# A change to a kernel

A Trainium2 kernel in raw Bass. Each change is traced through the code before it is run; then its result is given, and at the end why.

## The inputs

From the reference program:

~~~python
D_MODEL = 1024
BATCH = 1
SEQ = 256
DEPTH = 1
N_META = 16
EPS = 1e-6
SB_HEADS = 8
SB_HEAD_DIM = D_MODEL // 16
SB_WIDTH = SB_HEADS * SB_HEAD_DIM
SB_BLOCK = 128
GLA_HEADS = 4
GLA_DV = D_MODEL // 8
GLA_DK = GLA_DV // 2
GLA_WIDTH = GLA_HEADS * GLA_DV
GLA_KW = GLA_HEADS * GLA_DK
GLA_GATE_RANK = 16
GLA_TAU = 16.0
GLA_CHUNK = 64
MIX_WIDTH = SB_WIDTH + GLA_WIDTH
IN_SPLITS = [SB_WIDTH, SB_WIDTH, SB_WIDTH, GLA_KW, GLA_KW, GLA_WIDTH, GLA_WIDTH, GLA_GATE_RANK]
IN_COLS = sum(IN_SPLITS)
PEER_HEADS = 8
PEER_NKEYS = 128
PEER_TOPK = 16
PEER_QDIM = 128
PEER_HALF = PEER_QDIM // 2
N_EXPERTS = PEER_NKEYS * PEER_NKEYS
PEER_BLOCK = 256
N_HEADS = 8
HEAD_DIM = 128
ATTN_WIDTH = N_HEADS * HEAD_DIM
N_IDX_HEADS = 8
IDX_DIM = 64
TOPK_MAX = 256
CONV_WIDTH = D_MODEL
CONV_K = 3
D_FF = ((8 * D_MODEL // 3 + 255) // 256) * 256
Q_BLOCK = 128
IDX_SCALE = (N_IDX_HEADS ** -0.5) * (IDX_DIM ** -0.5)
PROJ_WIDTH = int(sum(_PROJ_SIZES))
_drawn_inputs = setup_inputs
def setup_inputs(seed=0):
    out = dict(first_inputs(seed))
    for name, value in second_inputs(seed + 1).items():
        if name != "x":
            out[name + "_2"] = value
    return out
def setup_inputs(seed=0):
    import zlib
    import numpy as np
    out = dict(_drawn_inputs(seed))
    spreads = {}
    factors = {'norm_ffn_g_2': 4.068, 'norm_final_g_2': 2.824}
    for name, (base, spread) in spreads.items():
        noise = np.random.default_rng([zlib.crc32(name.encode()), seed]).standard_normal(out[name].shape)
        drawn = base * np.exp(spread * noise) if base else spread * noise
        out[name] = __import__('jax').numpy.asarray(drawn.astype(out[name].dtype))
    for name, factor in factors.items():
        out[name] = (out[name] * factor).astype(out[name].dtype)
    return out
~~~

## The kernel

This version passes the check below. Parts that the changes do not touch are left out, as marked.

~~~python
import math
from contextlib import ExitStack
import numpy as np
import concourse.bass as bass
from concourse import mybir
F32 = mybir.dt.float32
F32R = mybir.dt.float32r
BF16 = mybir.dt.bfloat16
U32 = mybir.dt.uint32
ALU = mybir.AluOpType
ACT = mybir.ActivationFunctionType
AX = mybir.AxisListType
P = 128
D = 1024
C = D // P
META = 16
REAL = 256
T = META + REAL
# ... lines 19 to 29 left out
ROW = 2 * D
# ... lines 31 to 38 left out
D_FF = ((8 * D // 3 + 255) // 256) * 256
FF = D_FF // P
NEG = -(2.0 ** 100)
TAKEN = -(2.0 ** 127)
COLS = 128
BLOCK = 1024
RING = 4
LEAD = 2
def stages():
    counts = [("w_in_features", 16), ("w_in_values", 8), ("w_out", 8), ("w_peer_q", 8),
              ("w_in_2_features", 44),
              ("w_in_2_values", 8), ("w_in_2_gates", 16), ("w_conv_out_2", 8), ("w_attn_out_2", 8), ("w_out_2", 8),
              ("w_gate_up_2", 2 * D_FF // COLS), ("w_down_2", D_FF // COLS)]
# ... lines 52 to 56 left out
FIRST, COUNT, BLOCKS = stages()
# ... lines 58 to 67 left out
TILE0 = {}
_at = 0
for _name, _n in (("w_in_features", 16), ("w_in_values", 12), ("w_out", 8), ("w_peer_q", 8),
                  ("w_in_2_features", 44), ("w_in_2_values", 12),
                  ("w_in_2_gates", 16), ("w_conv_out_2", 8), ("w_attn_out_2", 8), ("w_out_2", 8), ("w_gate_up_2", 2 * FF)):
    TILE0[_name] = _at
    _at += _n
BANKS = 4
TILES = _at
BANK = [g % 2 if g < TILE0["w_out"] else g % BANKS for g in range(TILES)]
ORD = [BANK[:g].count(BANK[g]) for g in range(TILES)]
BEFORE = [[BANK[:g].count(bank) for bank in range(BANKS)] for g in range(TILES + 1)]
# ... lines 80 to 86 left out
def build(nc, stream, rows_dram, small_dram, keys_dram, kiwi_dram, gain_dram, x_dram, gain_rows_dram, meta_2_dram, out_dram):
    with ExitStack() as ctx:
        def sb(name, shape, dt=F32):
            return ctx.enter_context(nc.sbuf_tensor(name, shape, dt))
        def sem(name):
            return ctx.enter_context(nc.semaphore(name))
        ps = ctx.enter_context(nc.psum_tensor("ps", [P, 8, 512], F32))
        work = sb("work", [P, NKEYS * REAL])
        ring = sb("ring", [P, RING, BLOCK])
# ... lines 96 to 103 stand in the diff
        zeros = sb("zeros", [P, P])
        ident = sb("ident", [P, P])
        iota = sb("iota", [P, NKEYS])
        gain_rows = sb("gain_rows", [P, 2 * D])
        gain_f, gain_mix = gain_rows[:, 0:D], gain_rows[:, D:2 * D]
        meta_tok = sb("meta_tok", [META, D])
        x_meta_parts = sb("x_meta_parts", [P, C * PAIR], F32R)
        x_meta = x_meta_parts[:, :].rearrange("p (c r m) -> p c r m", c=C, r=2)
        spare = sb("spare", [P, 2 * T])
# ... lines 113 to 115 left out
        x_parts = {n: (tokens_of(x_hi, n), tokens_of(x_lo, n)) for n in (T, REAL)}
# ... lines 117 to 122 left out
        def carve(sizes, offsets=None):
            at, parts = 0, {}
            for name, n in sizes:
                parts[name] = work[:, at:at + n]
                if offsets is not None:
                    offsets[name] = at
                at += n
            assert at <= NKEYS * REAL, at
            return parts
        W = 3 * P
        one = carve([("feat", 16 * T), ("ones_t", T), ("vtok", 3 * D), ("kbd", 4 * P), ("vbd", 512),
# ... lines 134 to 161 left out
        sqh, rh = one["ke"], one["qall"][:, 0:2 * D].rearrange("p (k n) -> p k n", k=2)
# ... lines 163 to 171 left out
        for name, n in (("qp", PH * REAL), ("sc", CHAINS * 2 * NKEYS), ("v", 2 * TOPK), ("cand", SPREAD),
# ... lines 173 to 176 left out
                        ("diag", DIAGS * P), ("product", 2 * D), ("scaled", D), ("normed", D), ("stats", 24)):
# ... lines 178 to 184 left out
        two = carve([("feat2", 60 * T), ("v2", 3 * D), ("kidup", T), ("wi", 16), ("score", 2 * T),
# ... lines 186 to 189 left out
        feat2 = two["feat2"].rearrange("p (n t) -> p n t", n=60)
        v2 = two["v2"].rearrange("p (k n) -> p k n", k=3)
        score = two["score"].rearrange("p (t n) -> p t n", t=2)
        rel = two["rel"].rearrange("p (t n) -> p t n", t=2)
        selb = two["selb"].rearrange("p (t n) -> p t n", t=2)
        lm = two["lm"].rearrange("p (t n) -> p t n", t=2)
        pr = two["pr"].rearrange("p (t n) -> p t n", t=2)
        pT = two["pT"].rearrange("p (t n) -> p t n", t=2)
        ya = two["ya"].rearrange("p (c t) -> p c t", c=C)
# ... lines 199 to 207 stand in the diff
        sq_late = work[:, NKEYS * REAL - C * T:]
        landed = [sem(f"landed{i}") for i in range(RING)]
        block_begun, w_hi_ready, w_lo_ready = sem("block_begun"), sem("w_hi_ready"), sem("w_lo_ready")
        x_hi_ready, x_lo_ready = sem("x_hi_ready"), sem("x_lo_ready")
        keys_landed, kiwi_landed = sem("keys_landed"), sem("kiwi_landed")
        x_landed = [sem(f"x_landed{i}") for i in range(4)]
        small_landed, stored = sem("small_landed"), sem("stored")
        zeroed, consts = sem("zeroed"), sem("consts")
        vec_step, act_step, pool_step = sem("vec_step"), sem("act_step"), sem("pool_step")
        tile_ready = sem("tile_ready")
        tile_taken = [sem(f"tile_taken{i}") for i in range(BANKS)]
        squares_ready, folded, sum_ready, root_ready, normed = (
            sem(n) for n in ("squares_ready", "folded", "sum_ready", "root_ready", "normed"))
        glr_ready, glr_taken, gate_logits_ready, gate_biased, gate_soft = (
            sem(n) for n in ("glr_ready", "glr_taken", "gate_logits_ready", "gate_biased",
                             "gate_soft"))
        kbd_ready, z0_ready, z_ready, z_taken, soft_ready, sp_ready, s_ready, d_ready, a_ready = (
            sem(n) for n in ("kbd_ready", "z0_ready", "z_ready", "z_taken", "soft_ready", "sp_ready",
                             "s_ready", "d_ready", "a_ready"))
        vbd_ready, sb_out_ready, sb_mixed, pe_used_sp = (
            sem(n) for n in ("vbd_ready", "sb_out_ready", "sb_mixed", "pe_used_sp"))
        z0_taken, q_zeroed = sem("z0_taken"), sem("q_zeroed")
        k_wide, wide_ready, wide_taken, mix_hi, mix_lo = (
            sem(n) for n in ("k_wide", "wide_ready", "wide_taken", "mix_hi", "mix_lo"))
        head_sq, head_sum, head_logged, head_rooted = (
            sem(n) for n in ("head_sq", "head_sum", "head_logged", "head_rooted"))
        q_exp_in, q_exp, q_decayed, k_exp, k_decayed, k_used = (
            sem(n) for n in ("q_exp_in", "q_exp", "q_decayed", "k_exp", "k_decayed", "k_used"))
        gla_masked, gla_out_ready, silu_ready, gla_mixed = (
            sem(n) for n in ("gla_masked", "gla_out_ready", "silu_ready", "gla_mixed"))
        residual, meta_values_ready = sem("residual"), sem("meta_values_ready")
        key_scores_ready, key_scores_taken, tops_shifted, tops_exp, experts_chosen, gates_ready = (
            sem(n) for n in ("key_scores_ready", "key_scores_taken", "tops_shifted", "tops_exp",
                             "experts_chosen", "gates_ready"))
        row_landed = [sem(f"row_landed{i}") for i in range(ROWS)]
        row_used, dotted, diag_ready, x_turned = (
            sem(n) for n in ("row_used", "dotted", "diag_ready", "x_turned"))
        gains_landed = sem("gains_landed")
        tok_scaled, tok_rooted, tok_kept, tok_normed, tok_turned, kept_turned, tok_squared = (
            sem(n) for n in ("tok_scaled", "tok_rooted", "tok_kept", "tok_normed", "tok_turned", "kept_turned", "tok_squared"))
        early_hi, early_lo, xn_copied = sem("early_hi"), sem("early_lo"), sem("xn_copied")
        meta_hi, meta_lo = sem("meta_hi"), sem("meta_lo")
        kiwi_ready, kiwi_taken, idx_ready, idx_taken = (
            sem(n) for n in ("kiwi_ready", "kiwi_taken", "idx_ready", "idx_taken"))
        logits_ready, masked_ready, probs_ready, probs_scaled, probs_turned, turned_taken = (
            sem(n) for n in ("logits_ready", "masked_ready", "probs_ready", "probs_scaled",
                             "probs_turned", "turned_taken"))
        attn_ready, attn_taken, conv_ready, sigmoid_ready, conv_gated, mixed_ready = (
# ... lines 256 to 261 stand in the diff
        X_CONV, X_ATTN, X_MIXED, X_FFN = X_MIX + 1, X_MIX + 2, X_MIX + 3, X_MIX + 4
        HIDDEN0 = 2 * (X_FFN + 1)
        def split_hi(act, b, turn=None):
            if b >= BLOCKS:
                return
            t, k = (0, b % RING) if turn is None else (turn, b % RING)
            act.wait_ge(landed[k], t * 16 + 16 * (b // RING + 1))
            if turn is not None or b >= RING:
                act.wait_ge(block_begun, t * RING + (b - RING + 2))
            nc.scalar.activation(w_hi[:, k, :], ring[:, k, :], ACT.Copy).then_inc(w_hi_ready, 1)
        def split_lo(dve, b, turn=None):
            if b >= BLOCKS:
                return
            t, k = (0, b % RING) if turn is None else (turn, b % RING)
            dve.wait_ge(w_hi_ready, t * RING + (b + 1))
            nc.vector.tensor_tensor(w_lo[:, k, :], ring[:, k, :], w_hi[:, k, :].bitcast(F32),
                                    ALU.subtract).then_inc(w_lo_ready, 1)
        def operand_hi(act, n, src, ready, value, each=1, halves=(0, 1)):
            tokens = src.shape[2]
            for half in halves:
                if ready is not None:
                    act.wait_ge(ready, value + each * half)
                c = slice(4 * half, 4 * half + 4)
                nc.scalar.activation(x_parts[tokens][0][:, c, :], src[:, c, :], ACT.Copy).then_inc(x_hi_ready, 1)
        def operand_lo(dve, n, src, halves=(0, 1)):
            tokens = src.shape[2]
            for half in halves:
                dve.wait_ge(x_hi_ready, 2 * n + half + 1)
                c = slice(4 * half, 4 * half + 4)
                nc.vector.tensor_tensor(x_parts[tokens][1][:, c, :], src[:, c, :],
                                        x_parts[tokens][0][:, c, :].bitcast(F32),
                                        ALU.subtract).then_inc(x_lo_ready, 1)
        def bank_is_free(eng, g, turn=None):
            if turn is not None:
                eng.wait_ge(tile_taken[BANK[g]], turn + ORD[g])
            elif ORD[g]:
                eng.wait_ge(tile_taken[BANK[g]], ORD[g])
        def tile_is_taken(eng, g):
            eng.wait_ge(tile_taken[BANK[g]], ORD[g] + 1)
        def tiles_are_taken(eng, g):
            for bank in range(BANKS):
                if BEFORE[g][bank]:
                    eng.wait_ge(tile_taken[bank], BEFORE[g][bank])
        def norm_bank(k):
            return 2 if k == 2 else 7
        def bank_of(g):
            return ps[:, BANK[g], :]
        block = ctx.enter_context(nc.Block())
        @block.sync
        def _(sp):
# ... lines 312 to 320 left out
            with sp.Fori(1, BLOCKS // RING) as i:
# ... lines 322 to 327 left out
            for n in range(4):
                sp.wait_ge(out_ready, n + 1)
                part = slice(512 * n, 512 * n + 512)
                sp.dma_start(out_dram[:, part], ffa["out"][:, part]).then_inc(stored, 16)
            sp.wait_ge(stored, 64)
        @block.gpsimd
        def _(pool):
# ... lines 335 to 385 left out
            for n in range(C):
                tile_is_taken(pool, TILE0["w_conv_out_2"] + n)
                g.tensor_tensor(yco[:, n, :], yco[:, n, :], feat2[:, GB + n, META:],
# ... lines 389 to 391 left out
        @block.tensor
        def _(pe):
            mm = nc.tensor.matmul
            def norm(k, tokens):
                pe.wait_ge(folded, k + 1)
                mm(ps[:, norm_bank(k), 0:tokens], ones[:, 0:P], var[:, 0:tokens], start=True,
                   stop=True).then_inc(sum_ready, 1)
            def parts_ready(b, turn=0):
                pe.wait_ge(w_lo_ready, turn * RING + (b + 1))
            def column_block(b, g, tokens, turn=0, tile_turn=None, owed=False, operand=None, skip=0):
                parts_ready(b, turn)
                bank_is_free(pe, g, tile_turn)
                k, (xh, xl), out = b % RING, x_parts[tokens], bank_of(g)[:, 0:tokens - skip]
                products = [(c, part) for c in range(C) for part in ("hh", "hl")] + [(c, "lh") for c in range(C)]
                if operand is not None:
                    products = [(c, part) for part in ("hh", "lh", "hl") for c in range(C)]
                for n, (c, part) in enumerate(products):
                    w = w_lo if part == "lh" else w_hi
                    x = xl if part == "hl" else xh
                    if operand is not None and c % 4 == 0 and part != "lh":
                        pe.wait_ge(x_hi_ready if part == "hh" else x_lo_ready, 2 * operand + c // 4 + 1)
                    last = mm(out, w[:, k, c * P:(c + 1) * P], x[:, c, skip:], start=n == 0, stop=n == 3 * C - 1)
# ... lines 414 to 430 stand in the diff
                pe.wait_ge(meta_hi, layer)
                pe.wait_ge(meta_lo, layer)
                for n in range(COUNT[name] // 2):
                    b, g = FIRST[name] + 2 * n, TILE0[name] + 3 * n
                    k = b % RING
                    parts_ready(b + 1)
                    for j in range(3):
                        bank_is_free(pe, g + j)
                        out = bank_of(g + j)[:, 0:2 * COLS].rearrange("p (k n) -> p k n", k=2)
                        at = META + (j - 1) * P
                        for c in range(C):
                            hi = w_hi[:, k:k + 2, c * P:(c + 1) * P]
                            lo = w_lo[:, k:k + 2, c * P:(c + 1) * P]
                            if j == 0:
                                i = mm(out[0:PAIR], x_meta[:, c, :, :], hi, start=c == 0, stop=False)
                                if c == 0:
                                    i.then_inc(block_begun, 1)
                                last = mm(out[0:PAIR], x_meta[:, c, :, :], lo, start=False, stop=c == C - 1)
                                if c == 0 and n:
                                    last.then_inc(block_begun, 1)
                                continue
                            mm(out, xh[:, c, at:at + P], hi, start=c == 0, stop=False)
                            mm(out, xh[:, c, at:at + P], lo, start=False, stop=False)
                            last = mm(out, xl[:, c, at:at + P], hi, start=False, stop=c == C - 1)
                        last.then_inc(tile_ready, 1)
                        if between is not None:
# ... lines 457 to 465 left out
            def feature_block(n):
                column_block(n, n, T, operand=0 if n == 0 else None, skip=FEAT_SKIP[n])
# ... lines 468 to 509 left out
            def suffix_sums(h):
                pe.wait_ge(sp_ready, h + 1)
                if h < 8:
# ... lines 513 to 518 left out
                    mm(ps[:, 7, P:2 * P], ones[:, 0:P], s[:, 2 * P:W], start=False, stop=True,
                       skip_group_check=True).then_inc(s_ready, 1)
# ... lines 521 to 527 left out
            def meta_values(half):
                tile_is_taken(pe, TILE0["w_in_values"] + (6, 9)[half])
# ... lines 530 to 599 left out
            b0, g0 = FIRST["w_out"], TILE0["w_out"]
            mh, ml = x_parts[REAL]
            def mix_pass(k, step):
# ... lines 603 to 606 left out
                for c in ((4, 5, 6, 7), (0, 1), (2, 3))[step]:
                    for w, x in ((w_hi, mh), (w_hi, ml), (w_lo, mh)):
                        last = mm(out, w[:, slot, c * P:(c + 1) * P], x[:, c, :], start=step == 0 and first is None,
                                  stop=step == 2 and c == 3 and w is w_lo)
                        if step == 0 and k == 0 and c == 4 and w is w_hi:
                            last.then_inc(block_begun, 1)
                        first = last if first is None else first
                if step == 2:
                    if k:
                        first.then_inc(block_begun, 1)
                    last.then_inc(tile_ready, 1)
# ... lines 618 to 647 left out
            b0, g0 = FIRST["w_peer_q"], TILE0["w_peer_q"]
# ... lines 649 to 658 left out
            def open_rows(t):
                for c in range(C):
                    mm(ps[:, Y_BANK[t] + c // 4, P * (c % 4):P * (c % 4) + P],
                       res[:, c, META + P * t:META + P * t + P], ident[:, :], start=c % 4 == 0, stop=False,
                       skip_group_check=True)
# ... lines 664 to 704 left out
            def open_sums(chunks):
                for c in chunks:
                    tile_is_taken(pe, TILE0["w_out_2"] + c)
                    for t in range(2):
                        mm(ps[:, 4 + 2 * t + c // 4, P * (c % 4):P * (c % 4) + P],
                           res[:, c, META + P * t:META + P * t + P], ident[:, :], start=c % 4 == 0, stop=True,
                           skip_group_check=True)
            def row_tile(b, t, turn=0, n=0):
                parts_ready(b, turn)
                pe.wait_ge(x_lo_ready, turn * RING + (n + 1))
# ... lines 715 to 717 left out
                for x, w in ((x_hi, w_hi), (x_hi, w_lo), (x_lo, w_hi)):
                    for j in range(2):
                        last = mm(ps[:, 4 + 2 * t + j, :], x[:, at:at + P], w[:, k, 512 * j:512 * j + 512],
                                  start=False, stop=True, skip_group_check=True)
                        first = last if first is None else first
# ... lines 723 to 727 left out
            b0, g0 = FIRST["w_in_2_features"], TILE0["w_in_2_features"]
            for n in range(4):
                column_block(b0 + n, g0 + n, T, operand=X_MIX if n == 0 else None, skip=SKIP_2[n])
# ... lines 731 to 743 left out
            for n in range(16):
                t, h = n // 8, n % 8
                if n % 2 == 0:
                    column_block(b0 + 4 + n // 2, g0 + 4 + n // 2, T, skip=SKIP_2[4 + n // 2])
                if n == 0:
                    tiles_are_taken(pe, g0 + 4)
# ... lines 750 to 754 left out
                mm(ps[:, 4 + n % 2, 0:seen], feat2[rows, QI + h // 2, META + P * t:META + P * t + P],
                   two["kidup"][rows, 0:seen], start=True, stop=True).then_inc(idx_ready, 1)
            for n in range(3, 11, 2):
                with pe.Fori(n, n + 2) as i:
                    for k in range(RING):
                        column_block(b0 + k, g0 + k, T, i, i, skip=SKIP_2[n * RING])
            value_blocks("w_in_2_values")
            def attention_scores(n):
# ... lines 763 to 766 left out
                mm(ps[:, 4, 0:seen], feat2[:, QF + h, META + P * t:META + P * t + P],
                   feat2[:, KF + h, 0:seen], start=True, stop=True).then_inc(logits_ready, 1)
# ... lines 769 to 788 left out
                for c in range(t + 1):
                    last = mm(o, v2[:, 1 + c, cols], pT[:, n % 2, P * (c + 1):P * (c + 2)], start=False,
                              stop=c == t)
                last.then_inc(attn_ready, 1)
            b0, g0 = FIRST["w_in_2_gates"], TILE0["w_in_2_gates"]
            pe.wait_ge(idx_taken, 16)
# ... lines 795 to 801 stand in the diff
                if n == 0:
                    tiles_are_taken(pe, g0)
                if n >= 2:
                    attention_values(n - 2)
                if 1 <= n < 17:
                    attention_turn(n - 1)
                if n < 15:
                    attention_scores(n + 1)
            for n in range(2, 8):
                column_block(FIRST["w_conv_out_2"] + n, TILE0["w_conv_out_2"] + n, REAL)
            columns("w_attn_out_2", REAL, X_ATTN)
            columns("w_out_2", REAL, X_MIXED)
# ... lines 814 to 820 stand in the diff
                    first, _ = row_tile(b0 + k, 0, i, HIDDEN0 + k)
                    first.then_inc(block_begun, 1)
                    row_tile(b0 + k, 1, i, HIDDEN0 + k)
            for t in range(2):
                for k in range(turns * RING, FF):
                    _, last = row_tile(b0 + k, t, 0, HIDDEN0 + k)
                last.then_inc(down_ready, 1)
        @block.scalar
        def _(act):
# ... lines 830 to 838 left out
            def root(k):
# ... lines 840 to 842 left out
                link(a(rstd[:, 0:n], ps[:, norm_bank(k), 0:n], ACT.Ln, scale=1.0 / D, bias=eps[:, 0:1]))
                a(rstd[:, 0:n], rstd[:, 0:n], ACT.Exp, scale=-0.5).then_inc(root_ready, 1)
            def take(g, out, tokens, turn=0, rows=P):
                act.wait_ge(tile_ready, turn + g + 1)
                a(out, bank_of(g)[0:rows, 0:tokens], ACT.Copy).then_inc(tile_taken[BANK[g]], 1)
            def ahead(b, turn=None):
                split_hi(act, b + LEAD, turn)
            def value_tiles(name, out):
                for n in range(COUNT[name] // 2):
                    ahead(FIRST[name] + 2 * n)
                    ahead(FIRST[name] + 2 * n + 1)
                    for j in range(n % 2, 3, 2):
                        rows = P if j else PAIR
                        take(TILE0[name] + 3 * n + j, out[0:rows, j, 2 * COLS * n:2 * COLS * (n + 1)], 2 * COLS, rows=rows)
# ... lines 857 to 863 left out
            def take_feature(n):
                take(n, feat[:, FEAT_AT[n], FEAT_SKIP[n]:], T - FEAT_SKIP[n])
# ... lines 866 to 941 left out
            def mixed_hi(c, ready, at):
                act.wait_ge(ready, at)
                a(x_parts[REAL][0][:, c, :], mix[:, c, :], ACT.Copy).then_inc(mix_hi, 1)
            for s in range(16):
# ... lines 946 to 962 left out
                if s == 12:
                    head_squares(two_banks(sqh), ps[:, 2:4, :], gla_out_ready, 1)
                    tiles_are_taken(act, 16)
                    a(sil, feat[:, 12:16, META:], ACT.Silu).then_inc(silu_ready, 1)
# ... lines 967 to 970 left out
            act.wait_ge(tile_ready, TILE0["w_out"])
# ... lines 972 to 1036 left out
            def turned_part(half, tokens):
                n = tokens.stop - tokens.start
# ... lines 1039 to 1041 left out
            def part_hi(at, half, tokens, signal):
                src, c = turned_part(half, tokens)
                act.wait_ge(tok_turned, at)
                a(x_parts[T][0][:, c, tokens], src, ACT.Copy).then_inc(signal, 1)
            def part_copy(half, tokens, signal, at):
                act.wait_ge(signal, at)
                src, c = turned_part(half, tokens)
                a(xn_late[:, c, tokens], src, ACT.Copy).then_inc(xn_copied, 1)
# ... lines 1050 to 1083 left out
            for half in range(2):
                part_hi(4 + half, half, slice(META + P, T), x_hi_ready)
            b0, g0 = FIRST["w_in_2_features"], TILE0["w_in_2_features"]
            ahead(b0)
            for half in range(2):
                part_copy(half, slice(META + P, T), x_lo_ready, 2 * X_MIX + half + 1)
# ... lines 1090 to 1092 left out
            for n in range(4):
                if n > 1:
                    ahead(b0 + n)
                take(g0 + n, feat2[:, n, SKIP_2[n]:], T - SKIP_2[n])
# ... lines 1097 to 1100 left out
            for n in range(4, 12):
                if n > 4:
                    ahead(b0 + n)
                take(g0 + n, feat2[:, n, SKIP_2[n]:], T - SKIP_2[n])
            for n in range(3, 11, 2):
                with act.Fori(n, n + 2) as i:
                    for k in range(RING):
                        ahead(b0 + k, i)
                        skip = SKIP_2[n * RING]
                        take(g0 + k, feat2[:, i * RING + k, skip:], T - skip, i * RING)
# ... lines 1111 to 1130 left out
                a(ya[:, 4 * q:4 * q + 4, P * t:P * t + P],
                  ps[:, 6 + n % 2, :].rearrange("p (h m) -> p h m", h=4), ACT.Copy).then_inc(attn_taken, 1)
            for n in range(18):
                if n < 16:
                    ahead(FIRST["w_in_2_gates"] + n)
                else:
# ... lines 1137 to 1145 stand in the diff
                if 1 <= n < 17:
                    turned(n - 1)
                if n >= 2 and (n - 2) % 4 == 3:
                    outputs((n - 2) // 4)
            for n in range(2, 8):
# ... lines 1151 to 1156 stand in the diff
            for n in range(8):
                ahead(FIRST["w_attn_out_2"] + n)
            act.wait_ge(tile_ready, TILE0["w_out_2"])
            operand_hi(act, X_MIXED, ya, mixed_ready, 1)
            for n in range(8):
                ahead(FIRST["w_out_2"] + n)
                if n % 2:
                    tile_is_taken(act, TILE0["w_out_2"] + n - 1)
                    tile_is_taken(act, TILE0["w_out_2"] + n)
                    square(res[:, :, META:], sq_r, n // 2)
            root(2)
            operand_hi(act, X_FFN, tokens_of(sq_late, REAL), normed, 2 * 2 + 1)
            b0, g0 = FIRST["w_gate_up_2"], TILE0["w_gate_up_2"]
            def gate_tiles(turn=None):
                t = 0 if turn is None else turn
                for k in range(RING):
# ... lines 1173 to 1182 stand in the diff
                gate_tiles(i)
            def row_operand(src, b, turn=None):
                ahead(b, turn)
# ... lines 1186 to 1191 stand in the diff
                for k in range(RING):
                    row_operand(hidden[:, i * RING + k, :], b0 + k, i)
            for n in range(FF // RING * RING, FF):
                row_operand(hidden[:, n, :], b0 + n)
            for t in range(2):
                act.wait_ge(down_ready, t + 1)
                a(final_sq[:, t, :, :], ps[:, 4 + 2 * t:6 + 2 * t, :], ACT.Square,
                  accum_out=final_sum[:, t:t + 1]).then_inc(final_step, 1)
                act.wait_ge(final_step, 2 * t + 1)
                a(final_rstd[:, t:t + 1], final_sum[:, t:t + 1], ACT.Ln, scale=1.0 / D,
# ... lines 1202 to 1204 left out
        @block.vector
        def _(dve):
# ... lines 1207 to 1212 left out
            tt, ts, stt = v.tensor_tensor, v.tensor_scalar, v.scalar_tensor_tensor
            def fold(k, sq, piece):
                n = T if k == 0 else REAL
                dve.wait_ge(squares_ready, 4 * k + piece + 1)
                if piece:
                    link(tt(sq[:, 0:2, :], sq[:, 0:2, :], sq[:, 2 * piece:2 * piece + 2, :], ALU.add))
                if piece == 3:
                    tt(var[:, 0:n], sq[:, 0, :], sq[:, 1, :], ALU.add).then_inc(folded, 1)
                    dve.wait_ge(folded, k + 1)
            def norm(k, src, gain, dst, sq=None):
                n = T if k == 0 else REAL
                at = SMALL[gain][0]
                for piece in range(4):
                    if sq is not None:
                        fold(k, sq, piece)
                for half in range(2):
                    c = slice(4 * half, 4 * half + 4)
                    link(tt(dst[:, c, :], src[:, c, :], small[:, at + 4 * half:at + 4 * half + 4].unsqueeze(2)
                            .broadcast_to([P, 4, n]), ALU.mult))
                dve.wait_ge(root_ready, k + 1)
                for half in range(2):
                    c = slice(4 * half, 4 * half + 4)
                    tt(dst[:, c, :], dst[:, c, :], rstd[:, 0:n].unsqueeze(1).broadcast_to([P, 4, n]),
                       ALU.mult).then_inc(normed, 1)
            def take(g, out, tokens, turn=0, rows=P):
                dve.wait_ge(tile_ready, turn + g + 1)
                v.tensor_copy(out, bank_of(g)[0:rows, 0:tokens]).then_inc(tile_taken[BANK[g]], 1)
            def ahead(b, turn=None):
                split_lo(dve, b + LEAD, turn)
            def value_tiles(name, out):
                for n in range(COUNT[name] // 2):
                    ahead(FIRST[name] + 2 * n)
                    ahead(FIRST[name] + 2 * n + 1)
                    for j in range(1 - n % 2, 3, 2):
                        rows = P if j else PAIR
                        take(TILE0[name] + 3 * n + j, out[0:rows, j, 2 * COLS * n:2 * COLS * (n + 1)], 2 * COLS, rows=rows)
# ... lines 1249 to 1257 left out
            tt(x_meta[:, :, 1, :], tokens_of(sq1, T)[:, :, 0:META], x_meta[:, :, 0, :].bitcast(F32),
               ALU.subtract).then_inc(meta_lo, 1)
            ahead(-1)
            def take_feature(n):
                take(n, feat[:, FEAT_AT[n], FEAT_SKIP[n]:], T - FEAT_SKIP[n])
            def gate_bias():
                dve.wait_ge(gate_logits_ready, 1)
                bg = SMALL["b_gate"][0]
                for j in range(2):
                    ts(gx[:, j, :], ps[:, 4 + j, 0:T], small[:, bg + j:bg + j + 1], None,
                       ALU.add).then_inc(gate_biased, 1)
            def cumulate():
                dve.wait_ge(gate_soft, 1)
                link(stt(gx, gx, 0.0, gl, ALU.min, ALU.subtract))
                for j in range(2):
                    link(v.tensor_tensor_scan(gl[:, j, :], one["ones_t"], gx[:, j, :], 0.0, ALU.mult, ALU.add))
                link(ts(bcum, gl, 1.0 / GLA_TAU, None, ALU.mult))
                ts(nbc, bcum[:, :, META - 1:META + P:P], -1.0, None, ALU.mult)
                for j in range(2):
                    grp = bcum[:, j, META:].rearrange("p (i s) -> p i s", s=SUB)
                    link(tt(dq[:, j, :].rearrange("p (i s) -> p i s", s=SUB), grp,
                            grp[:, :, SUB // 2 - 1:SUB // 2].broadcast_to([P, SUBS, SUB]), ALU.subtract))
                ts(dq, dq, -CLAMP, CLAMP, ALU.max, ALU.min).then_inc(q_exp_in, 1)
            def decayed_queries():
# ... lines 1282 to 1293 left out
                for r in (1, 0):
                    tt(km[:, :, r, :], km[:, :, 0, :], feat[:, 10:12, 0:META], ALU.mult).then_inc(k_wide, 1)
                tt(kx, kx, feat[:, 10:12, META:META + P], ALU.mult).then_inc(k_wide, 1)
# ... lines 1297 to 1336 left out
            def scaled(n):
                if n < 8:
                    dve.wait_ge(z_ready, n + 1)
                    stt(zm[:, n, :], ps[:, 5, 0:W], SB_DIM ** -0.5, one["hide"], ALU.mult,
                        ALU.add).then_inc(z_taken, 1)
# ... lines 1342 to 1344 left out
            def softplus(n, cols):
# ... lines 1346 to 1348 left out
                stt(sp_[:, n % 2, 0:cols], zm[:, n, 0:cols], 0.0, soft[:, n % 2, 0:cols], ALU.max,
                    ALU.add).then_inc(sp_ready, 1)
            def log_weight(n, cols):
                dve.wait_ge(s_ready, n + 1)
                bank = 4 if n == 8 else 7
                tt(zm[:, n, 0:cols], zm[:, n, 0:cols], ps[:, bank, 0:cols], ALU.subtract).then_inc(d_ready, 1)
            def meta_value_blocks(half):
                cols = slice(256 * half, 256 * half + 256)
                dve.wait_ge(meta_values_ready, half + 1)
                tt(one["vbd"][:, cols], ps[:, 5, cols], one["bdm"][:, cols], ALU.mult).then_inc(vbd_ready, 1)
# ... lines 1359 to 1416 left out
            def add_tiles(name, norm_id, sq, done=0):
                for n in range(8):
# ... lines 1419 to 1421 left out
                    dve.wait_ge(tile_ready, g + 1)
                    tt(res[:, n, META:], res[:, n, META:], bank_of(g)[:, 0:REAL], ALU.add).then_inc(
# ... lines 1424 to 1447 left out
            def route_step(c, step):
# ... lines 1449 to 1501 left out
                else:
                    stt(expert[:, TOPK * c:TOPK * c + TOPK], R["i1"], float(NKEYS), R["i2"], ALU.mult,
                        ALU.add).then_inc(experts_chosen, 1)
# ... lines 1505 to 1560 left out
            def part_lo(half, tokens, ready, at, signal):
# ... lines 1562 to 1566 left out
                tt(x_parts[T][1][:, c, tokens], src, x_parts[T][0][:, c, tokens].bitcast(F32),
# ... lines 1568 to 1572 left out
            for n in range(SLOTS):
# ... lines 1574 to 1601 left out
                elif k == 34:
                    dve.wait_ge(meta_hi, 2)
                    tt(x_meta[:, :, 1, :], xn_late[:, :, 0:META], x_meta[:, :, 0, :].bitcast(F32),
# ... lines 1605 to 1608 left out
            b0, g0 = FIRST["w_in_2_features"], TILE0["w_in_2_features"]
            for half in range(2):
                part_lo(half, slice(META + P, T), x_hi_ready, 2 * X_MIX + half + 1, x_lo_ready)
# ... lines 1612 to 1620 left out
            for t in range(2):
                seen = META + P * (t + 1)
                for h in range(IDX_HEADS):
# ... lines 1624 to 1631 left out
                    if h:
                        link(tt(score[:, t, 0:seen], score[:, t, 0:seen], out, ALU.add))
                part = score[:, t, P * t:seen]
                link(tt(part, part, two["vis"], ALU.add))
            top8 = two["top8"]
            b = b0 + 12
            for t in range(2):
# ... lines 1639 to 1649 left out
                link(tt(part, part, two["vis"], ALU.add))
            at = SMALL["conv"][0]
            u = feat2[:, CU:CU + 8, :]
            for c in range(C):
                ahead(b)
                b += 1
                if c == 0:
                    tiles_are_taken(dve, g0 + CB + 8)
                w = [small[:, at + C * k + c:at + C * k + c + 1] for k in range(CONV_K)]
                link(tt(u[:, c, SKIP_2[CU]:], u[:, c, SKIP_2[CU]:], feat2[:, CC + c, SKIP_2[CU]:], ALU.mult))
                link(ts(yc[:, c, :], u[:, c, META:], w[2], None, ALU.mult))
                for k in (1, 0):
                    off = META - (CONV_K - 1) + k
                    link(stt(yc[:, c, :], u[:, c, off:off + REAL], w[k], yc[:, c, :], ALU.mult, ALU.add))
                i = tt(yc[:, c, :], yc[:, c, :], feat2[:, CB + c, META:], ALU.mult)
                link(i) if c < C - 1 else i.then_inc(conv_ready, 1)
# ... lines 1666 to 1671 stand in the diff
                seen = META + P * (t + 1)
                dve.wait_ge(logits_ready, n + 1)
                if n >= 2:
                    dve.wait_ge(probs_ready, n - 1)
                m = lm[:, n % 2, 0:seen]
                link(stt(m, ps[:, 4, 0:seen], HEAD_DIM ** -0.5, selb[:, t, 0:seen], ALU.mult, ALU.add))
                link(v.tensor_reduce(stat[:, n:n + 1], m, AX.X, ALU.max))
# ... lines 1679 to 1681 left out
                dve.wait_ge(probs_ready, n + 1)
                link(v.reciprocal(stat[:, 48 + n:49 + n], stat[:, 32 + n:33 + n]))
                link(ts(pr[:, n % 2, 0:META], pr[:, n % 2, META:PAIR], stat[:, 48 + n:49 + n], None, ALU.mult))
                m = pr[:, n % 2, META:META + seen]
                ts(m, m, stat[:, 48 + n:49 + n], None, ALU.mult).then_inc(probs_scaled, 1)
            mask_logits(0)
# ... lines 1688 to 1693 stand in the diff
            for n in range(8):
                ahead(FIRST["w_conv_out_2"] + n)
            operand_lo(dve, X_ATTN, ya)
            dve.wait_ge(sigmoid_ready, 1)
            for n in range(8):
                ahead(FIRST["w_attn_out_2"] + n)
                g = TILE0["w_attn_out_2"] + n
                dve.wait_ge(tile_ready, g + 1)
                gated = tt(yc[:, n, :], bank_of(g)[:, 0:REAL], feat2[:, GA + n, META:], ALU.mult)
                gated.then_inc(tile_taken[BANK[g]], 1)
                dve.wait_ge(tile_taken[BANK[g]], ORD[g] + 1)
                dve.wait_ge(conv_gated, n + 1)
                i = tt(ya[:, n, :], yc[:, n, :], yco[:, n, :], ALU.add)
                if n % 4 == 3:
                    i.then_inc(mixed_ready, 1)
            operand_lo(dve, X_MIXED, ya)
            add_tiles("w_out_2", 2, tokens_of(sq_late, REAL))
# ... lines 1711 to 1725 stand in the diff
                part = slice(k * REAL, (k + 1) * REAL)
                tt(x_lo[:, part], src, x_hi[:, part].bitcast(F32), ALU.subtract).then_inc(x_lo_ready, 1)
                ahead(b, turn)
            b0 = FIRST["w_down_2"]
            with dve.Fori(0, FF // RING) as i:
                for k in range(RING):
                    row_operand(hidden[:, i * RING + k, :], HIDDEN0 + k, b0 + k, i)
            for n in range(FF // RING * RING, FF):
                row_operand(hidden[:, n, :], HIDDEN0 + n, b0 + n)
            dve.wait_ge(gain_landed, 16)
            for t in range(2):
                dve.wait_ge(final_rooted, t + 1)
                for j in range(2):
                    part = slice(512 * j, 512 * j + 512)
                    stt(out_tok[:, t, part], ps[:, 4 + 2 * t + j, :], final_rstd[:, t:t + 1], ffa["gain"][:, part],
# ... lines 1741 to 1746 left out
def kernel(**inputs):
# ... lines 1748 to 1755 left out
    gate = a["w_gate_2"][0].reshape(D, FF // 2, 1, 2 * COLS)
    up = a["w_up_2"][0].reshape(D, FF // 2, 1, 2 * COLS)
    gate_up = np.concatenate([gate, up], axis=2).reshape(D, 2 * D_FF)
    stream = np.concatenate([
# ... lines 1760 to 1766 left out
        columns_to_blocks(a["w_conv_out_2"][0]),
# ... lines 1768 to 1787 left out
    tokens = np.concatenate([a["meta_tokens"], a["x"][0]])
    arrays = {"stream": stream, "rows": np.concatenate([a["expert_u"][0], a["expert_v"][0]], axis=1), "small": np.ascontiguousarray(small),
              "keys": np.ascontiguousarray(keys.reshape(P, -1)),
              "kiwi": np.ascontiguousarray(features(np.concatenate([ki, ki, wi], axis=1))),
              "gain": np.ascontiguousarray(np.broadcast_to(a["norm_final_g_2"], (P, D))),
              "gain_rows": np.ascontiguousarray(np.broadcast_to(
                  np.concatenate([a["norm_f_g"], a["norm_mix_g_2"][0]]), (P, 2 * D))),
              "meta_2": a["meta_tokens_2"],
              "tokens": np.ascontiguousarray(features(tokens.T))}
# ... lines 1797 to 1800 left out
    build(nc, dram["stream"], dram["rows"], dram["small"], dram["keys"], dram["kiwi"], dram["gain"], dram["tokens"], dram["gain_rows"], dram["meta_2"], out)
    r = run_bass_kernel_spmd(nc, [{f"in_{k}": v for k, v in arrays.items()}], core_ids=[0])
    got = r.results[0]["out_dram"]
    return np.ascontiguousarray(got.reshape(P, 2, D).transpose(1, 0, 2)).reshape(1, REAL, D)
~~~

## The check

Each version is built for the chip and then run in the instruction-level simulator with its race detector on. The run must end, and the outputs must be finite and agree with the reference within bounds. A version can fail by a data race, a semaphore race, a deadlock, NaN or inf, wrong values, a read of memory that it has not written, or a refusal by the build. The simulator fills memory that was never written with NaN and refuses most reads of bytes that still belong to an earlier tile.

## Change 1, to the kernel above

~~~diff
--- before.py
+++ after.py
@@ -96,8 +96,8 @@
         res = sb("res", [P, C, T])
         w_hi = sb("w_hi", [P, RING, BLOCK], F32R)
         w_lo = sb("w_lo", [P, RING, BLOCK], F32R)
-        x_hi = sb("x_hi", [P, C * T], F32R)
-        x_lo = sb("x_lo", [P, C * T], F32R)
+        x_pair = sb("x_pair", [P, 2, C * T], F32R)
+        x_hi, x_lo = x_pair[:, 0, :], x_pair[:, 1, :]
         small = sb("small", [P, SMALL_COLS])
         ones = sb("ones", [P, P])
         eps = sb("eps", [P, 1])
@@ -199,9 +199,10 @@
         yc = two["yc"].rearrange("p (c t) -> p c t", c=C)
         yco = two["yco"].rearrange("p (c t) -> p c t", c=C)
         QI, CU, CC, CB, KF, QF, GA, GB = 0, *range(4, 60, 8)
-        ffa = carve([("ffa", FF * REAL), ("sg", 2 * REAL), ("out", 2 * D), ("gain", D), ("final_sq", 2 * D), ("final", 4)])
+        ffa = carve([("ffa", FF * REAL), ("sg", 2 * REAL), ("up", 2 * REAL), ("out", 2 * D), ("gain", D), ("final_sq", 2 * D), ("final", 4)])
         hidden = ffa["ffa"].rearrange("p (n t) -> p n t", n=FF)
         sg = ffa["sg"].rearrange("p (n t) -> p n t", n=2)
+        up = ffa["up"].rearrange("p (n t) -> p n t", n=2)
         out_tok = ffa["out"].rearrange("p (t n) -> p t n", t=2)
         final_sq = ffa["final_sq"].rearrange("p (t j n) -> p t j n", t=2, j=2)
         final_sum, final_rstd = ffa["final"][:, 0:2], ffa["final"][:, 2:4]
@@ -256,6 +257,7 @@
             sem(n) for n in ("attn_ready", "attn_taken", "conv_ready", "sigmoid_ready", "conv_gated",
                              "mixed_ready"))
         vis_ready = sem("vis_ready")
+        gate_silu, hidden_ready = sem("gate_silu"), sem("hidden_ready")
         gain_landed, down_ready, final_step, final_rooted, out_ready = (
             sem(n) for n in ("gain_landed", "down_ready", "final_step", "final_rooted", "out_ready"))
         X_MIX = 2
@@ -414,17 +416,35 @@
                     if n == 0 or n == 1 and owed:
                         last.then_inc(block_begun, 1)
                 last.then_inc(tile_ready, 1)
-            def columns(name, tokens, operand, owed=False):
+            def paired_block(b, g, tokens, turn=0, tile_turn=None, owed=False, operand=None, skip=0):
+                parts_ready(b, turn)
+                bank_is_free(pe, g, tile_turn)
+                k, out = b % RING, bank_of(g)
+                xh, pair = x_parts[tokens][0], x_pair[:, :, 0:C * tokens].rearrange("p r (c t) -> p r c t", c=C)
+                for c in range(C):
+                    if operand is not None and c % 4 == 0:
+                        pe.wait_ge(x_hi_ready, 2 * operand + c // 4 + 1)
+                        pe.wait_ge(x_lo_ready, 2 * operand + c // 4 + 1)
+                    last = mm(out, w_hi[:, k, c * P:(c + 1) * P], pair[:, :, c, skip:], start=c == 0, stop=False,
+                              skip_group_check=True)
+                    if c == 0:
+                        last.then_inc(block_begun, 1)
+                    last = mm(out[:, REAL:2 * REAL], w_lo[:, k, c * P:(c + 1) * P], xh[:, c, skip:], start=False,
+                              stop=c == C - 1, skip_group_check=True)
+                    if c == 0 and owed:
+                        last.then_inc(block_begun, 1)
+                last.then_inc(tile_ready, 1)
+            def columns(name, tokens, operand, owed=False, block=column_block):
                 b0, g0, n = FIRST[name], TILE0[name], COUNT[name]
                 looped = n // RING if n > 4 * RING else 0
                 if looped:
                     for k in range(RING):
-                        column_block(b0 + k, g0 + k, tokens, operand=operand if k == 0 else None)
+                        block(b0 + k, g0 + k, tokens, operand=operand if k == 0 else None)
                     with pe.Fori(1, looped) as i:
                         for k in range(RING):
-                            column_block(b0 + k, g0 + k, tokens, i, i)
+                            block(b0 + k, g0 + k, tokens, i, i)
                 for k in range(looped * RING, n):
-                    column_block(b0 + k, g0 + k, tokens, owed=owed and k == 0, operand=operand if k == 0 else None)
+                    block(b0 + k, g0 + k, tokens, owed=owed and k == 0, operand=operand if k == 0 else None)
             def value_blocks(name, between=None):
                 xh, xl = x_parts[T]
                 layer = 1 if name == "w_in_values" else 2
@@ -795,7 +815,7 @@
             attention_scores(0)
             for n in range(18):
                 if n < 16:
-                    column_block(b0 + n, g0 + n, T, owed=n == 0, skip=META)
+                    paired_block(b0 + n, g0 + n, T, owed=n == 0, skip=META)
                 else:
                     column_block(FIRST["w_conv_out_2"] + n - 16, TILE0["w_conv_out_2"] + n - 16, REAL,
                                  operand=X_CONV if n == 16 else None)
@@ -814,7 +834,7 @@
             open_sums(range(0, 6))
             norm(2, REAL)
             open_sums(range(6, 8))
-            columns("w_gate_up_2", REAL, X_FFN)
+            columns("w_gate_up_2", REAL, X_FFN, block=paired_block)
             b0, turns = FIRST["w_down_2"], FF // RING
             with pe.Fori(0, turns) as i:
                 for k in range(RING):
@@ -1137,9 +1157,9 @@
                     ahead(FIRST["w_conv_out_2"] + n - 16)
                 if n < 16:
                     probs(n)
-                    take(TILE0["w_in_2_gates"] + n, feat2[:, GA + n, META:], REAL)
                 if n == 15:
                     act.wait_ge(conv_ready, 1)
+                    act.wait_ge(tile_ready, TILE0["w_conv_out_2"])
                     operand_hi(act, X_CONV, yc, None, 0)
                 if n > 15:
                     take(TILE0["w_conv_out_2"] + n - 16, yco[:, n - 16, :], REAL)
@@ -1151,6 +1171,7 @@
                 ahead(FIRST["w_conv_out_2"] + n)
                 take(TILE0["w_conv_out_2"] + n, yco[:, n, :], REAL)
                 if n == 2:
+                    tiles_are_taken(act, TILE0["w_conv_out_2"])
                     a(feat2[:, GA:GA + 16, META:], feat2[:, GA:GA + 16, META:], ACT.Sigmoid).then_inc(sigmoid_ready, 1)
             tiles_are_taken(act, TILE0["w_attn_out_2"])
             operand_hi(act, X_ATTN, ya, None, 0)
@@ -1173,10 +1194,8 @@
                     ahead(b0 + k, t)
                     if k < 2:
                         g = g0 + k
-                        act.wait_ge(tile_ready, t * RING + (g + 1))
-                        if turn is not None:
-                            act.wait_ge(tile_taken[BANK[g + 2]], t + ORD[g + 2])
-                        a(sg[:, k, :], bank_of(g)[:, 0:REAL], ACT.Silu).then_inc(tile_taken[BANK[g]], 1)
+                        act.wait_ge(tile_taken[BANK[g]], t + (ORD[g] + 1))
+                        a(sg[:, k, :], sg[:, k, :], ACT.Silu).then_inc(gate_silu, 1)
             act.dma_start(ffa["gain"], gain_dram).then_inc(gain_landed, 16)
             gate_tiles()
             with act.Fori(1, FF // 2) as i:
@@ -1186,6 +1205,7 @@
                 k = b % RING
                 a(x_hi[:, k * REAL:(k + 1) * REAL], src, ACT.Copy).then_inc(x_hi_ready, 1)
             tiles_are_taken(act, g0 + 2 * FF)
+            act.wait_ge(hidden_ready, FF)
             nc.scalar.preload_act_table_set("natural_log_exp_and_others")
             b0 = FIRST["w_down_2"]
             with act.Fori(0, FF // RING) as i:
@@ -1666,6 +1686,9 @@
             for n in range(b, b0 + COUNT["w_in_2_features"]):
                 ahead(n)
             value_tiles("w_in_2_values", v2)
+            def take_pair(g, out, turn=0):
+                dve.wait_ge(tile_ready, turn + g + 1)
+                return v.tensor_reduce(out, bank_of(g).rearrange("p (r t) -> p t r", r=2), AX.X, ALU.add)
             stat = two["stat"]
             def mask_logits(n):
                 t = n // 8
@@ -1688,6 +1711,8 @@
             for n in range(16):
                 ahead(FIRST["w_in_2_gates"] + n)
                 scale_probs(n)
+                take_pair(TILE0["w_in_2_gates"] + n, feat2[:, GA + n, META:]).then_inc(
+                    tile_taken[BANK[TILE0["w_in_2_gates"] + n]], 1)
                 if n < 15:
                     mask_logits(n + 1)
             operand_lo(dve, X_CONV, yc)
@@ -1711,15 +1736,23 @@
             norm(2, res[:, :, META:], "norm_ffn", tokens_of(sq_late, REAL))
             operand_lo(dve, X_FFN, tokens_of(sq_late, REAL))
             b0, g0 = FIRST["w_gate_up_2"], TILE0["w_gate_up_2"]
-            with dve.Fori(0, FF // 2) as i:
+            def hidden_tiles(turn=None):
+                i = 0 if turn is None else turn
                 for k in range(RING):
                     ahead(b0 + k, i)
-                    if k > 1:
-                        g = g0 + k
-                        dve.wait_ge(tile_taken[BANK[g - 2]], i + (ORD[g - 2] + 1))
-                        dve.wait_ge(tile_ready, i * RING + (g + 1))
-                        tt(hidden[:, i * 2 + (k - 2), :], bank_of(g)[:, 0:REAL], sg[:, k - 2, :],
-                           ALU.mult).then_inc(tile_taken[BANK[g]], 1)
+                    g = g0 + k
+                    if k < 2:
+                        if turn is not None:
+                            dve.wait_ge(hidden_ready, i * 2 + (k - 1))
+                        take_pair(g, sg[:, k, :], i * RING).then_inc(tile_taken[BANK[g]], 1)
+                        continue
+                    take_pair(g, up[:, k - 2, :], i * RING).then_inc(tile_taken[BANK[g]], 1)
+                    dve.wait_ge(tile_taken[BANK[g]], i + (ORD[g] + 1))
+                    dve.wait_ge(gate_silu, i * 2 + (k - 1))
+                    tt(hidden[:, i * 2 + (k - 2), :], up[:, k - 2, :], sg[:, k - 2, :], ALU.mult).then_inc(hidden_ready, 1)
+            hidden_tiles()
+            with dve.Fori(1, FF // 2) as i:
+                hidden_tiles(i)
             def row_operand(src, n, b, turn=None):
                 k, t = b % RING, 0 if turn is None else turn
                 dve.wait_ge(x_hi_ready, t * RING + (n + 1))
~~~

### Trace

1. Hunks in order:
   - `x_hi` and `x_lo` become halves of one tensor, `x_pair`.
   - `ffa` gains `up` (512 columns), so `out`, `gain`, `final_sq` and `final` shift.
   - Semaphores `gate_silu` and `hidden_ready` are added.
   - `paired_block` is added, and `columns` takes a block function.
   - The gates and `w_gate_up_2` use `paired_block`.
   - ACT loses its gate `take`. It gains a `tile_ready` wait before X_CONV and a `tiles_are_taken` before the sigmoid.
   - ACT's silu works in place on `sg` and counts `gate_silu`. ACT waits `hidden_ready` before the row operands.
   - DVE gains `take_pair`, uses it in the gates, and `hidden_tiles` replaces its gate_up loop.

2. `x_pair` has the same bytes in total as the two old tensors. `tokens_of` already receives views such as `sq_late`, a slice of `work`, so a view is acceptable. `pair` is `x_pair[:, :, 0:C*tokens]` split as (c t), with row step C*T = 2176 elements. For tokens T, `x_pair[:, :, 0:2176]` with skip 16 leaves 256 tokens. For REAL it takes 0:2048 and 256 tokens. Both match the layouts that `x_parts` gives column blocks.

3. Arithmetic of `paired_block`. The first product streams 2 x 256 = 512 columns, one full 2 KiB bank: w_hi·x_hi in 0:256 and w_hi·x_lo in 256:512. The second adds w_lo·x_hi into 256:512. At c=0 `start` clears the whole bank and sets bits on all 512 columns, so the `start=False` product adds. The Trainium skill's PSUM page gives this clearing rule and the 512-column limit. After c=7 the halves sum to hh+hl+lh, the old three products. Both operands of each product are F32R.

4. Does the output shape agree? `out` is [128,512] and the moving operand is [128,2,256], with equal element counts and order. `value_blocks` reshaped its output to 3-D, while its stationary `x_meta[:, c, :, :]` is 3-D against 32 flat output rows. Columns 0:256 also end without a `stop=True`, under `skip_group_check`. The Trainium skill states that the last flag has no observable effect. Whether the builder objects to either is not in the printed lines; both remain a residual risk.

5. `block_begun` counts: one per block at c=0, plus one at the second product when owed. `column_block` incremented at n=0 and, when owed, n=1. The totals are equal. Matmuls complete in order, so a begun block still proves that the previous block's weight reads are over. `tile_ready` still rises once per tile.

6. Gates loop order. PE at n runs block n, values n-2, turn n-1, scores n+1. DVE at n runs ahead, scale_probs n, take n, mask n+1. At n=0, probs(0) needs mask(0), issued before the loop, and take 0 needs block 0, which needs only earlier tiles. At n=8, block 8 needs tile 4's bank, taken at DVE trip 4, and parts from DVE trip 6. PE's preceding turn 6 needs scale_probs(6), and scores 8 needs mask 7, which follows take 6. At n=15, block 15 needs work from trip 14 and earlier. No cycle appears.

7. Does X_CONV overwrite `x_hi` under a gate product? ACT's removed take 15 used to prove completion. Now `act.wait_ge(tile_ready, TILE0["w_conv_out_2"])` demands every gate tile first. DVE's `operand_lo` waits `x_hi_ready` after that, so `x_lo` is covered too. Block 15 needs nothing that ACT issues later, so this closes without a hang.

8. Does the sigmoid see all 16 tiles? DVE writes `feat2[:, GA + n, META:]` and increments `tile_taken` on the reduce itself. `tiles_are_taken(act, TILE0["w_conv_out_2"])` waits every bank's earlier total. Each bank's next writer waits `ORD[g]`, so the change of incrementing engine cannot disorder the count. Pool's wait before it reads GB lies in lines left out and unchanged.

9. `take_pair` views 512 columns as [256,2] and reduces the innermost axis in fp32: one PSUM input and a legal SBUF output on VectorE. PE reuses that bank only after the attached increment, so no bank conflict follows.

10. gate_up counts. FF=22, 44 blocks, looped=11; DVE runs turn 0 plus 1..10. Turn 0: take k=0,1 into `sg`; ACT waits `tile_taken` ORD+1, then makes `gate_silu` 1 and 2. DVE at k=2,3 waits 1 and 2, and `hidden_ready` becomes 1 and 2. Turn 1: k=0 waits 1, k=1 waits 2, so old products have read `sg` before it is rewritten. Turn 5 waits 9 and 10; turn 10 waits 19 and 20 and ends at 22, exactly `act.wait_ge(hidden_ready, FF)`.

11. `up` is written at k=2, then `dve.wait_ge(tile_taken[BANK[g]], i + (ORD[g] + 1))` orders the same-engine read that the Trainium skill's VectorE page warns about. Its rewrite next turn follows the `hidden_ready` wait. The in-place silu sits between `tile_taken` and `gate_silu`.

12. Could ACT and DVE block each other here? ACT before silu 0 issues ahead 0, preparing block 2; block 0 needs only earlier aheads. DVE then takes tile 0, ACT goes on to ahead 1, and tile 2 uses already split parts. Next turn's DVE waits depend on its own finished products. `paired_block` waits both `x_hi_ready` and `x_lo_ready` at c=0 and 4, and DVE issues `operand_lo` for X_FFN before entering the loop.

13. New offsets: `up` 6144–6656, `gain` 8704–9728, end 11780, far below `sq_late` at 30592. In `feat2`, 272 per tile, `up` covers CB tiles 22–24, whose last reader is the convolution on DVE itself. `gain` covers KF tiles 32–35, whose scores ACT consumed long before its DMA. These rewrites are ordered.

14. Row operands overwrite `x_hi` only after `tiles_are_taken(act, g0 + 2 * FF)`, so PE's gate_up reads are over. DVE's reads of `hidden` follow `x_hi_ready`, after all 22 products landed.

15. No certain fault was found. The riskiest new access is the reuse of `sg` by three steps, closed by `dve.wait_ge(hidden_ready, i * 2 + (k - 1))`. What remains is a possible builder objection to the matmul's shapes or group flags. The forecast is a pass.

Verdict before the run: it passes the check (chance of passing: 79 in 100).

### Result

The version passed the check. It also gave the right result on a Trainium2 chip.

## Why change 1 passed

A near version failed with a data race:

~~~text
RaceCondition: Single-core race (core 0)
WRITE(x_pair) without proper synchronization with prior op READ(x_pair) which is PE instruction #3458, but this WRITE is only synchronized with PE instructions through #3456.
Prior Instruction I-5066 :  PE Matmult out=[dt.float32@ps_set+1792:[[4096, 128], [1, 256]]] in=[dt.float32r@x_pair_set+16:[[4352, 128], [1, 256]], dt.float32r@w_lo_set+3072:[[4096, 128], [1, 128]]] start_tensor_calc=False stop_tensor_calc=False tile_size=(128, 128) tile_position=(0, 0) 
[cut]
~~~

From that version to this one:

~~~diff
--- before.py
+++ after.py
@@ -1160,4 +1160,5 @@
                 if n == 15:
                     act.wait_ge(conv_ready, 1)
+                    act.wait_ge(tile_ready, TILE0["w_conv_out_2"])
                     operand_hi(act, X_CONV, yc, None, 0)
                 if n > 15:
~~~

The easiest break is the reuse of `x_hi` at X_CONV. Earlier, ACT's `take` of the gate tiles waited on `tile_ready` before ACT ran `operand_hi(act, X_CONV, yc, None, 0)`. The change moves those takes to DVE, and that wait left ACT's queue with them. `conv_ready` says that `yc` is finished, not that PE has read the gate operands.

`act.wait_ge(tile_ready, TILE0["w_conv_out_2"])` restores the order. `tile_ready` rises on the last matmul of each tile, and the skill's tensor-engine page says that matmuls complete in program order. All 16 gate tiles are therefore finished with `x_pair` before ACT writes it. DVE's low half follows through `x_hi_ready`.

The near version lacks exactly this line. Its message names a write of `x_pair` against PE #3458, ordered only through #3456. The read starts at element 16, the gate skip `META`. The output at 1792 is 1536 + 256, the upper half of bank 3, and weight offset 3072 is slot 3, chunk 0. That is a gate tile's w_lo product, likely tile 15; the printed part of the message gives neither the tile nor the writing instruction.

The deciding rule comes from code and message: an operand that one engine reads may be overwritten by another engine only after a wait that covers its last reader.

The trace in hindsight. The forecast was right, and step 7 decided it: it found the removed take and the replacing wait that the near version lacks.

Step 13 has one false statement: "whose scores ACT consumed". The scores in `ps[:, 4, 0:seen]` are read by DVE, in `mask_logits`; ACT works on the masked result later. The recounted offsets 6144, 6656, 8704, 9728, 11780 and 30592 hold, as do step 10's counts up to 22.

Step 4's doubts over the matmul's shapes and group flags are settled by the passing build and run. Step 8 left Pool's sigmoid wait to lines left out.

To carry over. When a PSUM evacuation moves from one engine to another, check which later operand overwrite on the old engine relied on the `tile_ready` wait that moved away with it.
